# A change to a kernel

A Trainium2 kernel in raw Bass. Each change is traced through the code before it is run; then its result is given, and at the end why.

## The inputs

From the reference program:

~~~python
D_MODEL = 1024
BATCH = 1
SEQ = 256
DEPTH = 1
MIX_WIDTH = D_MODEL
MLSTM_WIDTH = MIX_WIDTH // 2
MLSTM_HEADS = 4
MLSTM_HEAD_DIM = MLSTM_WIDTH // MLSTM_HEADS
MLSTM_CHUNK = 128
MLSTM_M_INIT = -1e30
HYENA_WIDTH = MIX_WIDTH - MLSTM_WIDTH
HYENA_GROUPS = 4
HYENA_GROUP_DIM = HYENA_WIDTH // HYENA_GROUPS
HYENA_ORDER = 2
HYENA_DIRS = 2
HYENA_BANDS = 16
HYENA_EMB_DIM = 1 + 2 * HYENA_BANDS
HYENA_FILTER_HIDDEN = 64
HYENA_WINDOW_SHIFT = 0.05
HYENA_SLOW_DECAY = -math.log(1e-2) / 1.5
HYENA_FAST_DECAY = -math.log(1e-2) / 0.3
SHORT_CONV = 3
N_GATE_COLS = 4 * MLSTM_HEADS
PROJ_COLS = 4 * MLSTM_WIDTH + N_GATE_COLS + (HYENA_ORDER + 1) * HYENA_WIDTH
N_EXPERTS = 16
EC_CAPACITY_FACTOR = 2
EXPERT_FF = 2 * D_MODEL
RMS_EPS = 1e-6
DEPTH_2 = 2
CTX_LEN = 256
GRID_W = 64
HEAD_DIM = 64
NA_HEADS = 6
NA_WIN_ROWS = 8
NA_WIN_COLS = 16
GLA_HEADS = 4
GLA_DK = 32
GLA_DV = 64
GLA_RANK = 16
GLA_GATE_NORM = 16.0
GLA_CHUNK = 64
GQA_Q_HEADS = 6
GQA_KV_HEADS = 2
Q_BLOCK = 128
def setup_inputs(seed=0):
    out = dict(first_inputs(seed))
    for name, value in second_inputs(seed + 1).items():
        if name != "x":
            out[name + "_2"] = value
    return out
def setup_inputs(seed=0):
    import zlib
    import numpy as np
    out = dict(_drawn_inputs(seed))
    spreads = {}
    factors = {'g_mix': 4.938,
     'conv_qk_b': 23.071,
     'mlstm_norm_g': 8.0,
     'hy_freq': 3.54,
     'hyena_norm_g': 5.263,
     'g_ffn': 3.836,
     'g_final': 3.102,
     'ctx_2': 4.089,
     'b_ada_2': 5.517,
     'na_rpb_2': 64.0,
     'gla_wa2_2': 6.03,
     'gla_ba_2': 57.158,
     'gla_norm_w_2': 8.0,
     'gqa_qnorm_w_2': 8.0,
     'gqa_knorm_w_2': 8.0}
    for name, (base, spread) in spreads.items():
        noise = np.random.default_rng([zlib.crc32(name.encode()), seed]).standard_normal(out[name].shape)
        drawn = base * np.exp(spread * noise) if base else spread * noise
        out[name] = jnp.asarray(drawn.astype(out[name].dtype))
    for name, factor in factors.items():
        out[name] = (out[name] * factor).astype(out[name].dtype)
    return out
~~~

## The kernel

This version passes the check below. Parts that the changes do not touch are left out, as marked.

~~~python
from contextlib import ExitStack
import concourse.bass as bass
from concourse import mybir
import numpy as np
ALU = mybir.AluOpType
ACT = mybir.ActivationFunctionType
AX = mybir.AxisListType
F32 = mybir.dt.float32
P = 128
D = 1024
KD = D // P
T = 256
# ... lines 13 to 16 left out
NE = 16
# ... lines 18 to 24 left out
ALPHA = 4.0 ** 0.25
NB = 8
ALL_BANKS = tuple(range(NB))
# ... lines 28 to 31 left out
X, C = 0, 1
# ... lines 33 to 41 left out
    at, out = 0, {}
# ... lines 43 to 113 left out
def build(nc, I, out):
    ctx = ExitStack()
    with ctx:
        def sb(name, shape):
            return ctx.enter_context(nc.sbuf_tensor(name, shape, F32))
        def sem(name):
            return ctx.enter_context(nc.semaphore(name))
# ... lines 121 to 127 left out
        XC = sb("XC", [P, KD, 2 * T])
        xT = XC[:, :, 0:T]
        arena = sb("arena", [P, 28700])
        def at(start, *shape):
            n = int(np.prod(shape))
            v = arena[:, start:start + n]
            if len(shape) == 2:
                v = v.rearrange("p (a b) -> p a b", b=shape[1])
            if len(shape) == 3:
                v = v.rearrange("p (a b c) -> p a b c", b=shape[1], c=shape[2])
            return v
        def pc(name, j=0, n=1):
            a = pcol[name][0] + j
            return par[:, a:a + n]
        def tb(name):
            return tab[:, slice(*tcol[name])]
        ident, ones = tb("ident"), tb("ones")
# ... lines 145 to 151 left out
        def KS(o, which, n, k=1):
# ... lines 153 to 169 left out
        T1 = at(23600, 8 * T)
# ... lines 171 to 176 left out
        rs = at(27328, T)
# ... lines 178 to 196 left out
        htok = at(2048, TT, D)
# ... lines 198 to 204 left out
        ysb = at(26112, D)
# ... lines 206 to 212 left out
        wa2 = at(1408, 4, P).rearrange("p (l d) x -> p l d x", l=2)
        mod2 = mod2early
# ... lines 215 to 220 stand in the diff
        gav = at(5248, 6, P)
        mu, rs2 = at(6016, T), at(6272, T)
        sga = at(6016, 2, 2 * T)
        nak, gak, nav = at(12288, 3, 3 * T), at(14592, 2, 3 * T), at(16128, 6, 384)
        naq, gaq, glqk, glv = at(18432, 3, T), at(19200, 3, T), at(19968, 2, T), at(20480, 2, T)
# ... lines 226 to 228 left out
        HID = at(18432, 22, T)
        gsq = at(6016, 2, T)
        grt = at(6528, 2, T)
        khat, ktok = at(22272, 2, T), at(22784, 4, P)
        WW = at(24064, 42, 64)
# ... lines 234 to 240 stand in the diff
        og = [og_x, at(17920, 2, T)]
        AB2 = [at(9216, 2, T), at(21760, 2, T)]
# ... lines 243 to 249 left out
        PT = [[XC[:, 4 * e:4 * e + 4, T:2 * T] for e in range(2)], [U[:, 4 * e:4 * e + 4, :] for e in range(2)]]
# ... lines 251 to 255 left out
        ps = [ctx.enter_context(nc.psum_tensor(f"ps{b}", [P, 512], F32)) for b in range(NB)]
        full = [sem(f"full{b}") for b in range(NB)]
        free = [sem(f"free{b}") for b in range(NB)]
        place = {}
        turn_of, uses = {}, [0] * NB
        def open_bank(pe, name, banks=ALL_BANKS):
            assert name not in place, name
            n = turn_of[banks] = turn_of.get(banks, -1) + 1
            b = banks[n % len(banks)]
            use = uses[b]
            uses[b] += 1
            place[name] = (b, use)
            if use:
                pe.wait_ge(free[b], use)
            return ps[b]
        def close_bank(ins, name):
            ins.then_inc(full[place[name][0]], 1)
        def read_bank(eng, name):
            b, use = place[name]
            eng.wait_ge(full[b], use + 1)
            return ps[b]
        def chain(eng, own):
# ... lines 278 to 281 left out
            def step(ins, sem=None, frees=None):
                if frees is not None:
                    b, use = place[frees]
                    sem, value = free[b], use + 1
                else:
                    sem = sem or own
                    value = count(sem)
                ins.then_inc(sem, 1)
                eng.wait_ge(sem, value)
            def tell(sem):
                count(sem)
                eng.sem_inc(sem, 1)
# ... lines 294 to 298 left out
        landed = [sem(f"landed{i}") for i in range(LANES)]
# ... lines 300 to 321 stand in the diff
        sg_ready, hid_done, hdt_ready = sem("gate_silu_ready"), sem("hidden_done"), sem("hidden_by_feature")
# ... lines 323 to 332 left out
        (ab_ready, u_ready, lr_ready, zb_ready, abs_ready, log_ready, sums_ready, gsq_ready, gsqrt_ready,
         groot_ready, gnorm_ready, nm_ready, pe_ready, pn_ready, pt_ready, res_ready,
# ... lines 335 to 340 stand in the diff
            return w.rearrange("(k p) n -> p k n", p=P)[:, :, a:a + n]
# ... lines 342 to 346 left out
        stream = [(f"ada{j}", ada_slot(w_ada, j)) for j in range(5)]
        for j, (n, a) in enumerate((("q", 0), ("k", 512), ("v", 1024), ("o", 1536), ("x1", 2064), ("x2", 2576), ("z", 3088))):
            stream += [(n, cols(w_in, a, 512)), (f"ada{5 + j}", ada_slot(w_ada, 5 + j))]
        stream += [(f"ada0_{j}", ada_slot(I["w_ada_2"][0], j)) for j in range(12)]
        late = [(f"ada1_{j}", ada_slot(I["w_ada_2"][1], j)) for j in range(12)]
        stream += late[:6] + [(f"out{j}", cols(w_out, 512 * j, 512)) for j in range(2)] + late[6:]
        n_before = len(stream)
        GROUPS = NE // 4
        UNITS = 8
        def second(l, st):
# ... lines 357 to 359 left out
            part = {n: cols(wi, a, w) for n, a, w in
                    (("gl_g", 1664, 288), ("gl_lr", 1920, 32), ("gl_qkv", 1152, 512), ("gl_kv", 1280, 384), ("ga_q", 1952, 384),
                     ("ga_kv", 2336, 256), ("na_q", 0, 384), ("na_k", 384, 384), ("na_v", 768, 384))}
# ... lines 363 to 384 left out
        for stage, name in (("gla1", "gl_kv"), ("gqa_kv1", "ga_kv"), ("na_k1", "na_k"), ("na_v1", "na_v")):
# ... lines 386 to 388 left out
        for g in range(GROUPS):
# ... lines 390 to 393 left out
        for s, (kind, i) in enumerate(STEPS):
            if kind == "down":
                g = i // 8
                w = I["w_down"][0, 4 * g:4 * g + 4].rearrange("e (f p) n -> p f e n", p=P)
                stream += [(f"down{g}_{f}", w[:, f]) for f in (2 * (i % 8), 2 * (i % 8) + 1)]
            else:
                e = i // 2
                w = I["w_" + kind][0, e].rearrange("(k p) n -> p k n", p=P)
                stream += [(f"{kind}{e}_{h}", w[:, 2 * h:2 * h + 2, :]) for h in (2 * (i % 2), 2 * (i % 2) + 1)]
            if s in CTX_AT:
                stream += CTX_STAGES[CTX_AT[s]][1]
# ... lines 405 to 411 stand in the diff
            def run(s):
# ... lines 413 to 421 left out
        place_of, after = [], []
        top = 0
        for n, (name, src) in enumerate(stream):
# ... lines 425 to 451 left out
        def pe_second(pe, take, release, release_with):
# ... lines 453 to 459 left out
            def project(item, spec, banks, parts=1, st=None, turn=None, kt=KD):
                held = {}
                for h in range(parts):
                    w = take(item if parts == 1 else item[:-2] + "ab"[h] + item[-2:])
                    for name, regions in spec:
                        if h == 0:
                            held[name] = open_bank(pe, name, banks)
                        for r, (rows_, region) in enumerate(regions):
                            last = all(r2[1] <= rows_[0] or rows_[1] <= r2[0] for r2, _ in regions[r + 1:])
                            for kk in range(kt // parts):
                                k = h * (kt // parts) + kk
                                if turn is not None and name == spec[0][0] and r == 0:
                                    pe.wait_ge(u_ready[st], KD * turn + k + 1)
# ... lines 473 to 480 left out
            def whole(parts):
                for _ in parts:
                    assert False
# ... lines 484 to 525 left out
            def na_qk(name, N, banks, parts=1):
                spec = [(f"na_{name}0{N}", [features(0, 0), features(T, P)]), (f"na_{name}1{N}", [features(0, 2 * P)])]
                return project(f"na_{name}{N}", spec, banks, parts)
            def na_v(N, banks, parts=1):
# ... lines 530 to 595 left out
                b = open_bank(pe, "gls" + N, banks)
                close_bank(mm(b[:], tb2("half64"), gsq.rearrange("p c t -> p (c t)"), start=True, stop=True), "gls" + N)
# ... lines 598 to 604 stand in the diff
                N, bk = "c0", CTX_BANKS
                def parts(stage, work):
# ... lines 607 to 620 left out
                yield from parts("na_q", na_qk("q", N, bk, 2))
                yield "na_q"
                yield from parts("na_k", na_qk("k", N, bk, 2))
# ... lines 624 to 645 left out
                def turn(n):
# ... lines 647 to 680 left out
                def mean(r):
                    b = open_bank(pe, f"lm{r}{N}", bk)
                    for k in range(KD):
                        pe.wait_ge(res_ready[C], KD * r + k + 1)
                        m = mm(b[:, 0:T], ones, XC[:, k, T:2 * T], start=(k == 0), stop=(k == KD - 1))
                    close_bank(m, f"lm{r}{N}")
# ... lines 687 to 695 left out
                pe.wait_ge(hj_ready[C], 11)
                b = [open_bank(pe, f"fr{i}_{N}", bk) for i in range(4)]
                for j in range(11):
# ... lines 699 to 708 left out
                    else:
                        release_with(f"fr3_{N}")
                    yield f"fr{j}"
                mean(1)
                yield "mean1"
                variance(C, 1, 0, N, bk)
                yield "var1"
                N = "c1"
                whole(gates(C, 1, N, bk, 2))
# ... lines 718 to 724 left out
                yield from parts("na_k1", na_qk("k", N, bk, 2))
                head_roots(C, N, bk, 1, 3)
                yield "na_k1"
                keys_turned(1, N, bk)
                yield from parts("na_v1", na_v(N, bk, 2))
# ... lines 730 to 737 stand in the diff
                whole(gqa_q(N, bk))
                for n in range(3):
                    level(n, X, 1 + l, N, GLA_BANKS)
                whole(gqa_kv(N, bk))
                for n in range(3, 6):
# ... lines 743 to 749 stand in the diff
                head_roots(X, N, bk, 0, 2 * l + 1)
                head_roots(X, N, bk, 1, 2 * l + 2)
                gla_out(X, 1 + l, N, bk)
                whole(na_v(N, bk))
# ... lines 754 to 781 left out
                def turn(n):
# ... lines 783 to 798 left out
                for j in range(NU // 4):
                    if 4 * j + 4 < NU:
                        scores(j + 1)
                    turn(4 * j)
                    turn(4 * j + 1)
                    if j:
                        values(j - 1)
                    turn(4 * j + 2)
                    turn(4 * j + 3)
# ... lines 808 to 814 stand in the diff
                    if k == KD - 1:
                        close_bank(m, name)
                def tile(b, w, c, src, turn=None, kt=KD):
                    for k in range(kt):
                        if turn is not None:
                            pe.wait_ge(u_ready[X], KD * turn + k + 1)
                        m = mm(b, w[:, k, c:c + P], src[:, k, :], start=(k == 0), stop=(k == kt - 1))
                    return m
                for m_ in range(KD):
                    if m_ % 4 == 0:
                        w = take(f"wo{m_ // 4}{N}")
                    b = open_bank(pe, f"wo{m_}_{N}")
                    close_bank(tile(b[:, 0:T], w, P * (m_ % 4), oT[X]), f"wo{m_}_{N}")
                    if m_ % 4 == 3:
# ... lines 829 to 841 stand in the diff
                for m_ in range(KD):
                    w = take(f"fo{m_}{N}")
                    b = open_bank(pe, f"fo{m_}_{N}")
                    close_bank(tile(b[:, 0:T], w, 0, HID, kt=22), f"fo{m_}_{N}")
# ... lines 846 to 853 stand in the diff
        def _(pe):
            mm = nc.tensor.matmul
            taken = [0]
            def take(name):
                n = taken[0]
                assert stream[n][0] == name, (stream[n][0], name)
                taken[0] += 1
                pe.wait_ge(landed[n % LANES], landing[n])
                return slot(n, stream[n][1])
            def release(ins):
                ins.then_inc(drained, 1)
                freed.append((drained, 1 + sum(s is drained for s, _ in freed)))
            def release_with(name):
                b, use = place[name]
                freed.append((full[b], use + 1))
# ... lines 869 to 905 left out
            def sums(name, src, count):
                pe.wait_ge(sq_ready, count)
                b = open_bank(pe, name, MIX_BANKS)
                for k in range(KD):
                    m = mm(b[:, 0:T], ones, src[:, k, :], start=(k == 0), stop=(k == KD - 1))
                close_bank(m, name)
# ... lines 912 to 916 left out
            pe.wait_ge(hid_ready, 1)
# ... lines 918 to 920 left out
            pe.wait_ge(hid_ready, 2)
# ... lines 922 to 931 left out
            for o in range(2):
                pe.wait_ge(ks_ready, 2 * (o + 1))
# ... lines 934 to 946 left out
            T1v = T1.rearrange("p (a b) -> p a b", b=T)
# ... lines 948 to 980 left out
            for t in range(TT):
                for d in range(2):
                    o = b[:, 8 * t + 4 * d:8 * t + 4 * d + 4]
                    whole = (t == 1) == (d == 0)
# ... lines 985 to 1160 left out
            for s, (kind, i) in enumerate(STEPS):
# ... lines 1162 to 1177 left out
                    down(g, 2 * p, dn)
                    down(g, 2 * p + 1, dn)
# ... lines 1180 to 1186 stand in the diff
            def a(out_, in_, f, **kw):
                return nc.scalar.activation(out_, in_, f, **kw)
            def a_rows(name, j):
# ... lines 1190 to 1195 left out
                step(a(stages[name][:, j % 2, :], b[:], ACT.Copy), frees=f"row_{name}{j}")
# ... lines 1197 to 1199 left out
            for i in range(2):
# ... lines 1201 to 1203 left out
                step(a((hid, hid2)[i][0:64, :], hid2[0:64, :], ACT.Sin), hid_ready)
# ... lines 1205 to 1215 left out
            def root(name, out_, n, k):
                read_bank(act, name)
                step(a(out_, ps[place[name][0]][:, 0:n], ACT.Sqrt, scale=1.0 / D, bias=tb("eps")), frees=name)
                tell(root_ready)
# ... lines 1220 to 1230 left out
            act.wait_ge(g_ready, 1)
# ... lines 1232 to 1284 left out
        def act_moe(act, step, tell, ada2, context):
            a = nc.scalar.activation
            def root(name):
                b = read_bank(act, name)
                step(a(rs, b[:, 0:T], ACT.Sqrt, scale=1.0 / D, bias=tb("eps")), frees=name)
                tell(root_ready)
# ... lines 1291 to 1300 left out
            for k in range(KD):
                b = read_bank(act, f"xs{k}")
                step(a(xs[:, k, :], b[:], ACT.Copy), frees=f"xs{k}")
                tell(xs_ready)
            for g2 in range(2):
                b = read_bank(act, f"ct{g2}")
                step(a(CT[:, 2 * g2:2 * g2 + 2, :], b[:].rearrange("p (a b) -> p a b", a=2), ACT.Copy), frees=f"ct{g2}")
                tell(ct_ready)
            def silu(e):
                for u in range(2):
                    b = read_bank(act, f"gu{e}{u}")
                    step(a(hidm[u], b[:, 0:T], ACT.Silu), sg_ready)
            def by_feature(e):
                b = read_bank(act, f"hd{e}")
                step(a(hdT[:, e % 4].rearrange("p f s -> p (f s)"), b[:], ACT.Copy), frees=f"hd{e}")
# ... lines 1316 to 1318 left out
            for s, (kind, i) in enumerate(STEPS):
# ... lines 1320 to 1322 left out
                    silu(i // 2)
# ... lines 1324 to 1330 stand in the diff
            T1v = T1.rearrange("p (a b) -> p a b", b=T)
            if k != 1:
                step(tt(T1v, src, src, ALU.mult), sq_ready)
            if k == 3:
                read_bank(dve, "col_ada0_2")
            step(stt(out=A1, in0=scale, scalar=1.0, in1=gain, op0=ALU.add, op1=ALU.mult))
            dve.wait_ge(root_ready, k)
            step(v.reciprocal(rs, rs))
            for j in range(KD):
                step(stt(out=hT[:, j, :], in0=src[:, j, :], scalar=A1[:, j:j + 1], in1=rs, op0=ALU.mult, op1=ALU.mult))
                step(ts(hT[:, j, :], hT[:, j, :], shift[:, j:j + 1], None, ALU.add))
            tell(h_ready)
        def dve_mixers(dve, step, tell):
            v = nc.vector
            tt, ts, stt = v.tensor_tensor, v.tensor_scalar, v.scalar_tensor_tensor
            def turned(name, j):
                b = read_bank(dve, f"col_{name}{j}")
                if name == "ada":
                    step(tt(mod[:, 16 * j:16 * j + 16].rearrange("p (g i) -> p g i", i=4), b[:, 0:16].rearrange("p (i g) -> p g i", g=4),
                            pc("b_ada", 16 * j, 16).rearrange("p (g i) -> p g i", i=4), ALU.add), frees=f"col_{name}{j}")
# ... lines 1351 to 1362 left out
            for i in range(2):
                b = read_bank(dve, f"hid{i + 1}")
                if i:
                    ada1()
                    dve.wait_ge(hid_ready, 1)
# ... lines 1368 to 1404 left out
            T1v = T1.rearrange("p (a b) -> p a b", b=T)
# ... lines 1406 to 1434 left out
            dve.wait_ge(g_ln, 1)
# ... lines 1436 to 1557 left out
            dve.wait_ge(root_ready, 2)
# ... lines 1559 to 1571 left out
        def dve_moe(dve, step, tell, ada2, context):
            v = nc.vector
            tt, ts, stt = v.tensor_tensor, v.tensor_scalar, v.scalar_tensor_tensor
# ... lines 1575 to 1601 left out
            for t in range(TT):
                step(ts(sel[:, t].rearrange("p e s -> p (e s)"), which[:], tb("token")[:, t:t + 1], None, ALU.is_equal), frees="best0" if t else None)
            tell(sel_ready)
# ... lines 1605 to 1616 stand in the diff
            ctx_stage = stages_of(context())
            for s, (kind, i) in enumerate(STEPS):
# ... lines 1619 to 1625 left out
                elif kind == "gate" and g and i % UNITS < 4:
                    added(g - 1, i % UNITS)
                elif kind == "down" and i % 8 == 7:
                    for n in range(2):
                        b = read_bank(dve, f"dn{g}{n}")
# ... lines 1631 to 1641 stand in the diff
                step(stt(out=xT[:, j, :], in0=xT[:, j, :], scalar=pc("g_final", j), in1=rs, op0=ALU.mult, op1=ALU.mult), x3_ready)
        def act_second(act, step, tell):
            a = nc.scalar.activation
            def evac(name, dst, f=ACT.Copy, o=0, n=2 * T, width=P, frees=True, **kw):
# ... lines 1646 to 1650 left out
            def modulate(st, k):
                step(a(U[:, k, :], ctx_x[st][:, k, :], ACT.Identity, scale=A2[st][:, k:k + 1], bias=B2[st][:, k:k + 1]), u_ready[st])
            def gates(st, l, N):
                evac("gl_lr" + N, gllr[0:32, :], n=T, width=32)
                tell(lr_ready[st])
                if st == X or l == 0:
                    evac("gl_g" + N, glg, ACT.Silu)
            def gla(st, l, N):
                if st == X or l == 0:
                    evac("gl_qk" + N, glqk[:, 0, :], n=T, frees=False, scale=32 ** -0.5)
# ... lines 1661 to 1683 left out
            def head_roots(st, N, q):
                c, n = ((0, 3), (3, 2))[q]
                b = read_bank(act, f"gn{q}{N}")
                step(a(grow[st][0:64, c:c + n, :], b[0:64, 0:P * n].rearrange("p (c t) -> p c t", c=n), ACT.Sqrt,
                       scale=1 / 64, bias=tb("eps")[0:64]), frees=f"gn{q}{N}")
                tell(gsqrt_ready[st])
            def na_q(N):
                evac("na_q0" + N, naq[:, 0:2, :], scale=0.125)
                evac("na_q1" + N, naq[:, 2, :], n=T, scale=0.125)
            def na_k(st, l, N):
                evac("na_k0" + N, nak[:, 0:2, kslice(st, l)])
                evac("na_k1" + N, nak[:, 2, kslice(st, l)], n=T)
            def na_v(st, l, N):
# ... lines 1697 to 1699 left out
            def key_decays(l):
                act.wait_ge(sums_ready[C], l + 1)
                for d in range(2):
                    b = B[C + l][:, d, :]
                    step(a(khat[:, d, :], b, ACT.Exp, scale=-1.0, bias=b[:, T - 1:T] if d == 0 else b[:, 0:1]))
# ... lines 1705 to 1715 left out
            def gla_squares(st, run):
                act.wait_ge(og_ready, run + 1)
                step(a(gsq, og[st], ACT.Square), osq_ready)
            def gla_roots(st, N):
# ... lines 1720 to 1730 stand in the diff
            def remodulate(st, l, r):
                for k in range(KD):
                    act.wait_ge(xhat_ready[st], KD * (2 * l + r) + k + 1)
                    modulate(st, k)
            def context():
                N = "c0"
                act.wait_ge(ab_ready[C], 1)
# ... lines 1738 to 1783 left out
                def soft(n):
# ... lines 1785 to 1787 left out
                    for e in range(2):
                        step(a(Prc[:, n % 2, e, :], b[:, T * e:T * e + T], ACT.Exp, scale=1.0 if kind == "na" else 0.125,
                               bias=nmc[:, n % 2, e:e + 1], accum_out=smc[:, n % 2, e:e + 1]), frees=f"sc{n}{N}" if e else None)
# ... lines 1791 to 1809 left out
                for j in range(6):
                    yield f"fa{j}_a"
                    for i in range(2 if j < 5 else 1):
                        x = 2 * j + i
                        if x >= 2:
                            act.wait_ge(hj_ready[C], x - 1)
# ... lines 1816 to 1849 left out
            def latent(l):
# ... lines 1851 to 1867 left out
                for n in range(5, 8):
# ... lines 1869 to 1875 stand in the diff
                gla_roots(X, N)
                def soft(n):
# ... lines 1878 to 1880 left out
                    step(a(Pr[n % 8], b[:], ACT.Exp, scale=1.0 if kind == "na" else 0.125,
                           bias=nm[:, n % 8:n % 8 + 1], accum_out=sm[:, n % 8:n % 8 + 1]), frees=f"sc{n}{N}")
# ... lines 1883 to 1900 left out
                    turned(n + 3)
# ... lines 1902 to 1908 stand in the diff
                    tell(sga_ready[X])
                centred_squares(X, l, 1, N)
                norm_root(X, l, 1, N)
# ... lines 1912 to 1918 stand in the diff
            return context, first_modulation, latent
        def dve_second(dve, step, tell):
            v = nc.vector
            tt, ts, stt = v.tensor_tensor, v.tensor_scalar, v.scalar_tensor_tensor
            def enlarge(st):
                for k in range(KD):
                    dve.wait_ge(u_ready[st], k + 1)
                    x = ctx_x[st][:, k, :]
                    step(ts(x, x, ALPHA, None, ALU.mult))
            def gate_sums(st, l):
# ... lines 1929 to 1931 left out
                step(stt(out=AB2[st], in0=la[i], scalar=-1.0, in1=la[i], op0=ALU.mult, op1=ALU.max), abs_ready[st])
                dve.wait_ge(log_ready[st], l + 1)
                step(stt(out=la[i], in0=la[i], scalar=0.0, in1=AB2[st], op0=ALU.min, op1=ALU.subtract))
                step(ts(la[i], la[i], 1 / 16, None, ALU.mult))
# ... lines 1936 to 1945 left out
            def head_normed(st, l, N, q):
                ks = kslice(st, l)
# ... lines 1948 to 1985 left out
            def diagonal_blocks(st, run, N):
                for h in range(4):
# ... lines 1988 to 1992 left out
                    step(v.tensor_reduce(lr, lv.rearrange("p t (v x) -> p t x v", v=6), AX.X, ALU.add))
# ... lines 1994 to 2003 left out
            def gla_normed(st, run, l):
                dve.wait_ge(oroot_ready, run + 1)
                step(v.reciprocal(grt, grt))
                step(stt(out=og[st], in0=og[st], scalar=pc(f"gla_norm_{l}"), in1=grt, op0=ALU.mult, op1=ALU.mult))
                step(tt(oT[st][:, 3:5, :], og[st], glg, ALU.mult))
            def residual(st, l, name, m, o, gate, last):
                b = read_bank(dve, name)
                x = ctx_x[st][:, m, :]
# ... lines 2012 to 2029 stand in the diff
                step(v.reciprocal(rs2, rs2))
                for m in range(KD):
                    x = ctx_x[st][:, m, :]
                    step(stt(out=x, in0=x, scalar=pc(f"ln{r + 1}_g_{l}", m), in1=rs2, op0=ALU.mult, op1=ALU.mult), xhat_ready[st])
            def carried(st, l, r):
                n = 2 * l + r
                for m in range(KD):
                    x = ctx_x[st][:, m, :]
                    dve.wait_ge(u_ready[st], KD * (n + 1) + m + 1)
                    step(ts(x, x, ALPHA, AB_[st][:, m:m + 1], ALU.mult, ALU.add))
            def context():
                N = "c0"
                step(ts(A2[C], mod2[:, 0, 8:16, C], 1.0, None, ALU.add))
                step(v.tensor_copy(B2[C], mod2[:, 0, 0:8, C]), ab_ready[C])
# ... lines 2044 to 2120 left out
                for j in range(6):
                    for n in ("fa{}_a", "fa{}", "fb{}_a"):
                        yield n.format(j)
                    for i in range(2 if j < 5 else 1):
                        x = 2 * j + i
                        dve.wait_ge(sga_ready[C], x + 1)
# ... lines 2127 to 2154 left out
                state(1, N)
                yield "state1"
# ... lines 2157 to 2162 stand in the diff
                    level(n, X, 1 + l)
                dve.wait_ge(qe_exp, l + 1)
# ... lines 2165 to 2175 left out
                def largest(n):
# ... lines 2177 to 2180 left out
                    step(ts(m, m, -1.0 if kind == "na" else -0.125, None, ALU.mult), nm_ready[X])
# ... lines 2182 to 2185 left out
                def output(j):
                    kind, hp, _, _ = UNITS2[4 * j]
                    b = read_bank(dve, f"ov{j}{N}")
                    step(v.tensor_copy(oT[X][:, (0 if kind == "na" else 5) + hp, :], b[:, 0:T]), frees=f"ov{j}{N}")
                for j in range(NU // 4 + 1):
# ... lines 2191 to 2200 left out
                    if n < NU:
                        inverted(n + 2)
# ... lines 2203 to 2224 stand in the diff
                        x = xT[:, m, :]
                        step(ts(x, x, pc(f"ln2_b_{l}", m), None, ALU.add))
                    tell(out_ready)
            return context, latent
        def pool_mixers(pool, step, tell):
# ... lines 2230 to 2233 left out
            for m in range(12):
                pool.wait_ge(hx_evac, m // 4 + 1)
                x, y, tmp = hxc[:, m, :], hxp[:, m, :], at(12312, T)
                step(g.tensor_scalar(x, y[:, 0:T], pc("conv_hy_w", m), pc("conv_hy_b", m), ALU.mult, ALU.add))
                for j in (1, 2):
                    step(g.tensor_scalar(tmp, y[:, j:j + T], pc("conv_hy_w", 12 * j + m), None, ALU.mult))
                    step(g.tensor_tensor(x, x, tmp, ALU.add))
# ... lines 2241 to 2282 left out
        def _(sp):
# ... lines 2284 to 2289 left out
            sp.dma_start(xT, I["xT"].rearrange("(k p) t -> p k t", p=P)).then_inc(s_x, 16)
# ... lines 2291 to 2309 left out
            for n in range(n_before, len(stream)):
                if n == n_before + 4:
                    sp.wait_ge(xs_ready, 8)
                    sp.wait_ge(ct_ready, 2)
# ... lines 2314 to 2320 stand in the diff
                    else:
# ... lines 2322 to 2327 left out
            sp.dma_start(out.rearrange("(k p) t -> p k t", p=P), xT).then_inc(s_out, 16)
# ... lines 2329 to 2372 left out
~~~

## The check

Each version is built for the chip and then run in the instruction-level simulator with its race detector on. The run must end, and the outputs must be finite and agree with the reference within bounds. A version can fail by a data race, a semaphore race, a deadlock, NaN or inf, wrong values, a read of memory that it has not written, or a refusal by the build. The simulator fills memory that was never written with NaN and refuses most reads of bytes that still belong to an earlier tile. The race detector takes semaphore waits and drains, with what follows from them, as order. Queue order serves between TensorE's matmuls and transposes, except in the row-tile case below; on another engine it does not order a compute instruction's write after an earlier compute instruction's read, whatever the distance. It also counts as data races, when nothing orders them, two engines on one PSUM bank and 32-partition quadrant, reads included; two matmuls from different row tiles of one tiling mode into one bank and quadrant; and two Pool instructions in which different Q7 cores both read or both write the same 16 partitions, the cores being counted from each operand's start partition. A wait on an engine's compute instruction covers its earlier compute instructions. Most reads of SBUF or PSUM bytes last written under another tensor's name are refused, padding included.

## Change 1, to the kernel above

~~~diff
--- before.py
+++ after.py
@@ -215,6 +215,10 @@
         A2, B2, AB_ = ([at(1920 + 8 * (2 * i + s), 8) for s in range(2)] for i in range(3))
         nm, sm = at(1984, 8), at(1992, 8)
         nmc, smc = at(1976, 2, 2), at(1980, 2, 2)
+        RAW = T + 2
+        raw = at(9200, KD, RAW)
+        rawt = at(7152, 4, T)
+        GA, cc = at(2000, 8), at(2008, 4)
         ctx_x = [XC[:, :, 0:T], XC[:, :, T:2 * T]]
         U = at(2176, KD, T)
         S0 = [at(4224 + 512 * l, 2, T) for l in range(2)]
@@ -234,7 +238,7 @@
         def tabs(start, *shape):
             v = tab[:, start:start + int(np.prod(shape))]
             return v.rearrange("p (a b) -> p a b", b=shape[1]) if len(shape) == 2 else v
-        oT = [at(7168, KD, T), tabs(800, KD, T)]
+        oT = [at(7152, KD, T), tabs(800, KD, T)]
         la_x, B_x, og_x, qe = (tabs(800 + 512 * i, 2, T) for i in range(4))
         la = [la_x, at(16896, 2, T), at(18432, 2, T)]
         B = [B_x, at(17408, 2, T), at(18944, 2, T)]
@@ -300,22 +304,21 @@
         drained = sem("slots_drained")
         act_own, dve_own, pool_own = sem("act_step"), sem("dve_step"), sem("pool_step")
         pad_ready = sem("pads_ready")
-        hid_ready, hid2_ready = sem("hid_ready"), sem("hid2_ready")
+        hid_ready = sem("hid_ready")
         arg_ready = sem("sine_argument_ready")
         win_ready, win_used = sem("window_ready"), sem("window_used")
-        ks_ready, kspec_ready = sem("filters_ready"), sem("filter_spectra_ready")
+        ks_ready = sem("filters_ready")
         sq_ready, root_ready, h_ready = sem("squares_ready"), sem("roots_ready"), sem("h_ready")
         qk_evac, hx_evac, o_evac = sem("qk_evacuated"), sem("hx_evacuated"), sem("o_gate_ready")
         v_ready = sem("v_ready")
         conv_ready, qk_ready = sem("qk_convolved"), sem("qk_ready")
         z_ready, zt_ready, y_ready = sem("z_ready"), sem("z_by_token_ready"), sem("y_spectrum_ready")
-        g_ready, g_exp, g_ln = sem("gates_ready"), sem("gates_exp"), sem("gates_log")
+        g_ready, g_ln = sem("gates_ready"), sem("gates_log")
         lf_ready, diag_ready = sem("log_forget_ready"), sem("diagonals_ready")
         mx_ready, em_ready = sem("max_ready"), sem("exp_minus_max_ready")
         e_arg, e_ready, p_ready = sem("decay_argument"), sem("decay_ready"), sem("weights_ready")
         hs_ready, ss_ready, hn_ready = sem("h_summed"), sem("head_squares"), sem("h_normed")
         ym_ready, yh_ready = sem("y_mlstm_ready"), sem("y_hyena_ready")
-        x1_ready = sem("x_mixed")
         lg_max, lg_exp, aff_ready, best_ready = sem("logit_max"), sem("logit_exp"), sem("affinity_ready"), sem("best_by_expert")
         ht_ready, sel_ready = sem("h_by_token"), sem("selection_ready")
         xs_ready, ct_ready = sem("chosen_ready"), sem("combine_ready")
@@ -335,6 +338,8 @@
          mu_ready, cen_ready, csq_ready, lroot_ready, xhat_ready, sga_ready, hj_ready) = (
             [sem(n + "_x"), sem(n + "_ctx")] for n in names.split())
         ww_ready, sums_inverted = sem("bias_masked"), sem("softmax_sums_inverted")
+        raw_cols, raw_ready = sem("raw_columns_ready"), sem("raw_operand_ready")
+        raw_gate = sem("raw_gate_ready")
         qe_exp, qe_ready = sem("query_decay_exp"), sem("queries_decayed")
         x3_ready, row_ready, hc_ready = sem("x_first_block"), sem("modulation_row_ready"), sem("hyena_convolved")
         def cols(w, a, n):
@@ -405,7 +410,7 @@
         n_moe = len(stream)
         for l in range(2):
             part = second(l, X)
-            stream += part("gl_g", "gl_qkv", "ga_q", "ga_kv", "na_q", "na_k", "na_v", "wo0", "wo1")
+            stream += part("na_q", "gl_g", "gl_qkv", "ga_q", "ga_kv", "na_k", "na_v", "wo0", "wo1")
             stream += part(*[f"fi{j}" for j in range(11)], *[f"fo{m}" for m in range(KD)])
         def stages_of(engine):
             done = []
@@ -598,7 +603,7 @@
             def variance(st, r, l, N, banks):
                 b = open_bank(pe, f"lv{r}{N}", banks)
                 for k in range(KD):
-                    pe.wait_ge(csq_ready[st], KD * (2 * l + r) + k + 1)
+                    pe.wait_ge(csq_ready[st], KD * (2 * l + r + (st == X)) + k + 1)
                     m = mm(b[:, 0:T], ones, U[:, k, :], start=(k == 0), stop=(k == KD - 1))
                 close_bank(m, f"lv{r}{N}")
             def context():
@@ -730,8 +735,34 @@
                 yield "na_v1"
                 state(1, N, bk)
                 yield "state1"
+            def raw_tile(name, w, c, turn, ks=range(KD)):
+                b = ps[place[name][0]] if ks[0] else open_bank(pe, name)
+                for k in ks:
+                    pe.wait_ge(raw_ready, KD * turn + k + 1)
+                    m = mm(b[:, 0:RAW], w[:, k, c:c + P], raw[:, k, :], start=(k == 0), stop=(k == KD - 1))
+                if k == KD - 1:
+                    close_bank(m, name)
+            def raw_queries(l, mean=None):
+                w = take(f"na_qx{l}")
+                raw_tile(f"rq0x{l}", w, 0, 2 * l, range(4))
+                if mean:
+                    mean(1, KD - 1)
+                raw_tile(f"rq0x{l}", w, 0, 2 * l, range(4, KD))
+                if mean is None:
+                    b = open_bank(pe, "ssf")
+                    for k in range(KD):
+                        pe.wait_ge(csq_ready[X], k + 1)
+                        m = mm(b[:, 0:T], ones, T1[:, T * k:T * k + T], start=(k == 0), stop=(k == KD - 1))
+                    close_bank(m, "ssf")
+                raw_tile(f"rq1x{l}", w, P, 2 * l)
+                if mean:
+                    variance(X, 1, l - 1, f"x{l - 1}", ALL_BANKS)
+                raw_tile(f"rq2x{l}", w, 2 * P, 2 * l)
+                release_with(f"rq2x{l}")
             def latent(l):
                 N, bk = f"x{l}", MAIN_BANKS
+                if l == 0:
+                    raw_queries(0)
                 whole(gates(X, l, N, bk, 2 * l))
                 forget_gates(X, l, N, bk)
                 whole(gla(X, l, N, bk))
@@ -743,7 +774,6 @@
                     level(n, X, 1 + l, N, GLA_BANKS)
                 head_sums(X, N, bk, 0, 3 * l + 2)
                 head_sums(X, N, bk, 1, 3 * l + 3)
-                whole(na_qk("q", N, bk))
                 for n in range(6, 9):
                     level(n, X, 1 + l, N, GLA_BANKS)
                 whole(na_qk("k", N, bk))
@@ -808,7 +838,7 @@
                 values(NU // 4 - 1)
                 pe.wait_ge(o_ready, l + 2)
                 def mean(r, k):
-                    pe.wait_ge(res_ready[X], KD * (2 * l + r) + k + 1)
+                    pe.wait_ge(res_ready[X], KD * (2 * l + r + 1) + k + 1)
                     name = f"lm{r}{N}"
                     b = ps[place[name][0]] if k else open_bank(pe, name)
                     m = mm(b[:, 0:T], ones, xT[:, k, :], start=(k == 0), stop=(k == KD - 1))
@@ -829,13 +859,20 @@
                         release_with(f"wo{m_}_{N}")
                     if m_:
                         mean(0, m_ - 1)
+                w = take(f"fi0{N}")
+                raw_tile(f"ra0{N}", w, 0, 2 * l + 1, range(4))
                 mean(0, KD - 1)
+                raw_tile(f"ra0{N}", w, 0, 2 * l + 1, range(4, KD))
+                raw_tile(f"ra1{N}", w, P, 2 * l + 1)
                 variance(X, 0, l, N, ALL_BANKS)
-                for j in range(11):
+                raw_tile(f"rb0{N}", w, T, 2 * l + 1)
+                raw_tile(f"rb1{N}", w, T + P, 2 * l + 1)
+                release_with(f"rb1{N}")
+                for j in range(1, 11):
                     w = take(f"fi{j}{N}")
                     for x, kind in enumerate(("fa", "fb")):
                         b = open_bank(pe, f"{kind}{j}_{N}")
-                        tile(b[:, 0:T], w, T * x, U, 2 * l + 1 if j + x == 0 else None)
+                        tile(b[:, 0:T], w, T * x, U, 2 * l + 1 if j == 1 and x == 0 else None)
                         close_bank(tile(b[:, T:2 * T], w, T * x + P, U), f"{kind}{j}_{N}")
                     release_with(f"fb{j}_{N}")
                 pe.wait_ge(hj_ready[X], 11 * (l + 1))
@@ -846,8 +883,11 @@
                     release_with(f"fo{m_}_{N}")
                     if m_:
                         mean(1, m_ - 1)
-                mean(1, KD - 1)
-                variance(X, 1, l, N, ALL_BANKS)
+                if l == 0:
+                    raw_queries(1, mean)
+                else:
+                    mean(1, KD - 1)
+                    variance(X, 1, l, N, ALL_BANKS)
             return context, latent
         block = ctx.enter_context(nc.Block())
         @block.tensor
@@ -1180,7 +1220,6 @@
                 ctx_stage(s)
             for r in range(4):
                 combine(GROUPS - 1, r, ALL_BANKS)
-            sums("ssf", T1v, 3)
             for l in range(2):
                 latent(l)
         def act_mixers(act, step, tell):
@@ -1324,7 +1363,6 @@
                 elif kind == "down" and i % 8 == 0:
                     by_feature(i // 2 + 3)
                 ctx_stage(s)
-            root("ssf")
         def modulated(dve, step, tell, gain, scale, shift, k, src):
             v = nc.vector
             tt, ts, stt = v.tensor_tensor, v.tensor_scalar, v.scalar_tensor_tensor
@@ -1605,12 +1643,14 @@
             for t in range(TT):
                 step(tt(selg[:, t].rearrange("p e s -> p (e s)"), sel[:, t].rearrange("p e s -> p (e s)"), gate[:], ALU.mult), frees="best1" if t else None)
             tell(sel_ready)
-            def added(g, r):
+            def added(g, r, sem=None):
                 b = read_bank(dve, f"cb{g}{r}")
                 for x in range(2):
                     m = 2 * r + x
                     step(stt(out=xT[:, m, :], in0=b[:, T * x:T * x + T], scalar=mod[:, 40 + m:41 + m], in1=xT[:, m, :],
                              op0=ALU.mult, op1=ALU.add), frees=f"cb{g}{r}" if x else None)
+                    if sem:
+                        tell(sem)
             dve.wait_ge(s_x, 32)
             dve.wait_ge(xs_ready, 8)
             dve.wait_ge(ct_ready, 2)
@@ -1631,11 +1671,13 @@
                         step(v.tensor_copy(ysb[:, W * n:W * n + W], b[:]), frees=f"dn{g}{n}")
                         tell(y_evac)
                 ctx_stage(s)
+            step(ts(A2[X], mod2[:, 0, 8:16, X], 1.0, None, ALU.add))
+            step(v.tensor_copy(B2[X], mod2[:, 0, 0:8, X]))
+            step(tt(GA, A2[X], pc("g_final", 0, 8), ALU.mult))
+            step(v.memset(raw[:, :, T], 0.0))
+            step(v.tensor_copy(raw[:, :, T + 1], B2[X]), raw_cols)
             for r in range(4):
-                added(GROUPS - 1, r)
-            step(tt(T1.rearrange("p (a b) -> p a b", b=T), xT, xT, ALU.mult), sq_ready)
-            step(ts(A2[X], mod2[:, 0, 8:16, X], 1.0, None, ALU.add))
-            step(v.tensor_copy(B2[X], mod2[:, 0, 0:8, X]), ab_ready[X])
+                added(GROUPS - 1, r, res_ready[X])
             dve.wait_ge(root_ready, 4)
             step(v.reciprocal(rs, rs))
             for j in range(KD):
@@ -1720,11 +1762,19 @@
                 evac("gls" + N, grt, ACT.Sqrt, scale=1 / 64, bias=tb("eps"))
                 tell(oroot_ready)
             def centred_squares(st, l, r, N):
+                if st == X and 2 * l + r < 3:
+                    for m in range(KD):
+                        raw_operand(2 * l + r + 1, m)
                 evac(f"lm{r}{N}", mu, n=T, scale=1.0 / D)
                 tell(mu_ready[st])
                 for k in range(KD):
                     act.wait_ge(cen_ready[st], KD * (2 * l + r) + k + 1)
                     step(a(U[:, k, :], ctx_x[st][:, k, :], ACT.Square), csq_ready[st])
+            def raw_operand(turn, m):
+                act.wait_ge(res_ready[X], KD * turn + m + 1)
+                if m == 0:
+                    act.wait_ge(raw_cols, turn + 1)
+                step(a(raw[:, m, 0:T], xT[:, m, :], ACT.Copy, scale=GA[:, m:m + 1]), raw_ready)
             def norm_root(st, l, r, N):
                 evac(f"lv{r}{N}", rs2, ACT.Sqrt, n=T, scale=1.0 / D, bias=tb("ln_eps"))
                 tell(lroot_ready[st])
@@ -1869,7 +1919,6 @@
                     level(n, X, 1 + l)
                 for q in range(2):
                     head_roots(X, N, q)
-                na_q(N)
                 na_k(X, l, N)
                 gla_squares(X, 1 + l)
                 na_v(X, l, N)
@@ -1902,7 +1951,11 @@
                 centred_squares(X, l, 0, N)
                 norm_root(X, l, 0, N)
                 remodulate(X, l, 0)
-                for j in range(11):
+                for i in range(2):
+                    act.wait_ge(raw_gate, 2 * l + i + 1)
+                    step(a(sga[:, 0, T * i:T * i + T], rawt[:, i, :], ACT.Silu, bias=cc[:, i:i + 1]))
+                tell(sga_ready[X])
+                for j in range(1, 11):
                     if j >= 2:
                         act.wait_ge(hj_ready[X], 11 * l + j - 1)
                     evac(f"fa{j}_{N}", sga[:, j % 2, :], ACT.Silu)
@@ -1912,7 +1965,12 @@
                 if l == 0:
                     remodulate(X, l, 1)
             def first_modulation():
-                act.wait_ge(ab_ready[X], 1)
+                for m in range(KD):
+                    raw_operand(0, m)
+                    step(a(T1[:, T * m:T * m + T], xT[:, m, :], ACT.Square), csq_ready[X])
+                b = read_bank(act, "ssf")
+                step(a(rs, b[:, 0:T], ACT.Sqrt, scale=1.0 / D, bias=tb("eps")), frees="ssf")
+                tell(root_ready)
                 for k in range(KD):
                     act.wait_ge(x3_ready, k + 1)
                     modulate(X, k)
@@ -2012,18 +2070,50 @@
                 step(stt(out=x, in0=b[:, o:o + T], scalar=mod2[:, l, gate + m, st:st + 1], in1=x, op0=ALU.mult, op1=ALU.add),
                      frees=name if last else None)
                 tell(res_ready[st])
+            def ahead_of(st, l, r):
+                bias = pc(f"ln{r + 1}_b_{l}", 0, 8)
+                ahead, base = (l, 24) if r == 0 else (l + 1, 0)
+                step(ts(A2[st], mod2[:, ahead, base + 8:base + 16, st], 1.0, None, ALU.add))
+                step(tt(B2[st], A2[st], bias, ALU.mult))
+                step(tt(B2[st], B2[st], mod2[:, ahead, base:base + 8, st], ALU.add))
+                step(ts(AB_[st], bias, ALPHA, None, ALU.mult))
+            def raw_columns(l, r):
+                ahead_of(X, l, r)
+                step(tt(GA, A2[X], pc(f"ln{r + 1}_g_{l}", 0, 8), ALU.mult))
+                step(ts(raw[:, :, T], GA, -1.0, None, ALU.mult))
+                step(v.tensor_copy(raw[:, :, T + 1], B2[X]), raw_cols)
+            def raw_value(name, i, scale, shift=None):
+                b = read_bank(dve, name)
+                t = rawt[:, i, :]
+                if shift is None:
+                    step(tt(t, b[:, 0:T], scale, ALU.mult))
+                else:
+                    step(stt(out=t, in0=shift, scalar=b[:, T:T + 1], in1=b[:, 0:T], op0=ALU.mult, op1=ALU.add))
+                    step(tt(t, t, scale, ALU.mult))
+                return b, t
+            def raw_queries(l, scale, shift=None):
+                for i in range(3):
+                    b, t = raw_value(f"rq{i}x{l}", i, scale, shift)
+                    step(ts(naq[:, i, :], t, b[:, T + 1:T + 2], 0.125, ALU.add, ALU.mult), frees=f"rq{i}x{l}")
+            def raw_hidden(l, N):
+                for i in range(2):
+                    b, t = raw_value(f"ra{i}{N}", i, rs2, mu)
+                    step(v.tensor_copy(cc[:, i:i + 1], b[:, T + 1:T + 2]), frees=f"ra{i}{N}")
+                    tell(raw_gate)
+                for i in range(2):
+                    b, t = raw_value(f"rb{i}{N}", 2 + i, rs2, mu)
+                    if i == 0:
+                        dve.wait_ge(sga_ready[X], 11 * l + 1)
+                    step(stt(out=HID[:, i, :], in0=t, scalar=b[:, T + 1:T + 2], in1=sga[:, 0, T * i:T * i + T], op0=ALU.add, op1=ALU.mult),
+                         frees=f"rb{i}{N}")
+                tell(hj_ready[X])
             def centre(st, l, r):
                 dve.wait_ge(mu_ready[st], 2 * l + r + 1)
                 for m in range(KD):
                     x = ctx_x[st][:, m, :]
                     step(tt(x, x, mu, ALU.subtract), cen_ready[st])
-                if 2 * l + r < 3:
-                    bias = pc(f"ln{r + 1}_b_{l}", 0, 8)
-                    ahead, base = (l, 24) if r == 0 else (l + 1, 0)
-                    step(ts(A2[st], mod2[:, ahead, base + 8:base + 16, st], 1.0, None, ALU.add))
-                    step(tt(B2[st], A2[st], bias, ALU.mult))
-                    step(tt(B2[st], B2[st], mod2[:, ahead, base:base + 8, st], ALU.add))
-                    step(ts(AB_[st], bias, ALPHA, None, ALU.mult))
+                if st == C:
+                    ahead_of(st, l, r)
             def normed(st, l, r):
                 n = 2 * l + r
                 dve.wait_ge(lroot_ready[st], n + 1)
@@ -2157,6 +2247,7 @@
             def latent(l):
                 N = f"x{l}"
                 if l == 0:
+                    raw_queries(0, rs)
                     enlarge(X)
                 gate_sums(X, l)
                 for n in range(3):
@@ -2203,22 +2294,27 @@
                         inverted(n + 3)
                 output(NU // 4 - 1)
                 tell(o_ready)
+                raw_columns(l, 0)
                 for m in range(KD):
                     residual(X, l, f"wo{m}_{N}", m, 0, 16, True)
                 centre(X, l, 0)
                 normed(X, l, 0)
+                raw_hidden(l, N)
                 carried(X, l, 0)
-                for j in range(11):
+                for j in range(1, 11):
                     dve.wait_ge(sga_ready[X], 11 * l + j + 1)
                     b = read_bank(dve, f"fb{j}_{N}")
                     step(tt(HID[:, 2 * j:2 * j + 2, :], sga[:, j % 2, :].rearrange("p (i t) -> p i t", i=2),
                             b[:].rearrange("p (i t) -> p i t", i=2), ALU.mult), frees=f"fb{j}_{N}")
                     tell(hj_ready[X])
+                if l == 0:
+                    raw_columns(l, 1)
                 for m in range(KD):
                     residual(X, l, f"fo{m}_{N}", m, 0, 40, True)
                 centre(X, l, 1)
                 normed(X, l, 1)
                 if l == 0:
+                    raw_queries(1, rs2, mu)
                     carried(X, l, 1)
                 else:
                     for m in range(KD):
@@ -2314,7 +2410,7 @@
                     sp.dma_start(arena[:, 0:n_tab2], I["tables2"]).then_inc(s_tab2, 16)
                     sp.dma_start(wa2[0:32], I["gla_wa2"]).then_inc(s_tab2, 16)
                     sp.dma_start(tab[:, 2 * P:2 * P + n_tab3], I["tables3"]).then_inc(s_tab2, 16)
-                if stream[n][0] in ("na_qx0", "gl_gx1"):
+                if stream[n][0] in ("ga_kvx0", "na_qx1"):
                     l = int(stream[n][0][-1])
                     if l == 0:
                         sp.wait_ge(x3_ready, KD)
~~~

### Trace

1. The diff, hunk by hunk.
 - Layout: `RAW` = 258, `raw` = arena 9200..11264, `rawt` = 7152..8176, `GA` = 2000..2008, `cc` = 2008..2012. `oT[X]` moves from 7168 to 7152, giving 7152..9200.
 - Semaphores: `hid2_ready`, `kspec_ready`, `g_exp`, `x1_ready` go; `raw_cols`, `raw_ready`, `raw_gate` come.
 - Stream: `na_q` becomes the first item of each latent layer.
 - PE: `variance` and `mean` for X wait 8 higher; `raw_tile` and `raw_queries` are added; `ssf` moves there; `fi0` goes through four raw tiles; `na_qk("q")` leaves `latent`.
 - ACT: `root("ssf")` moves to `first_modulation`; `raw_operand` is added; `na_q(N)` goes; two Silu calls on `rawt` replace the j = 0 evacuation.
 - DVE: `added` can signal `res_ready[X]`; A2/B2/AB_ are made earlier by `ahead_of`; `raw_columns`, `raw_value`, `raw_queries`, `raw_hidden` are added.
 - SP: the two trigger names change.

2. Does anything still use a removed semaphore? The printed lines do not name the four again; the omitted ones are undecided. `sq_ready` loses its last increment together with the `sums("ssf", T1v, 3)` that waited for it.

3. Counts of `res_ready[X]`: `added(GROUPS - 1, r, res_ready[X])` tells twice for each r, 8 in all. The mean of l=0, r=0, k=0 waits for 8*(0+1)+0+1 = 9, the first residual. The last, l=1, r=1, k=7, waits for 8*4+8 = 40, which is 8 + 32. `csq_ready[X]` gains 8 squares in `first_modulation`; `variance` adds `(st == X)`, so its first wait is 9. Both agree.

4. `raw_cols` goes to 1 in `dve_moe`, then 2, 3, 4 for (l,r) = (0,0), (0,1), (1,0). `raw_operand` waits for `turn + 1` with turns 0..3, so the values match. PE waits for `raw_ready` 8*turn+k+1, and ACT has waited for the columns at m = 0, so columns T and T+1 reach PE ordered through ACT.

5. Could the start deadlock? DVE adds the MoE output; ACT makes raw operands and squares; PE runs rq0, `ssf`, rq1, rq2; ACT takes the root and tells `root_ready`; DVE reaches `dve.wait_ge(root_ready, 4)`, then signals `x3_ready`. PE needs only `na_qx0`, which SP now issues before `ga_kvx0`, where it waits for `x3_ready`. No cycle shows. What SP waits for at `na_qx1` stands in omitted lines, but `gl_gx1` held the same position after `fo7x0`.

6. Does `raw` lie on live bytes? `AB2[X] = at(9216, 2, T)` overlaps it. `gate_sums(X, 0)` writes AB2 after DVE has read `rq2x0`, whose closing matmul is past all reads of raw. Turn 1 is written after attention, and DVE had waited for `log_ready` before that, so ACT's read of AB2 is past. The MoE owner of 9200..11264 is in omitted lines and is left undecided.

7. Are A2, B2, AB_ rewritten too early? `raw_columns(0, 0)` follows `enlarge`, which waits `u_ready[st], k + 1` for every k, so ACT's first modulation is done. `raw_columns(0, 1)` follows `carried(X, 0, 0)`, which waits for `u_ready` up to 16 and has itself read AB_. That closes. `GA` is read by ACT before `raw_ready`, which PE awaits before closing banks DVE reads, so its rewrite is ordered too.

8. Is `rawt` free? It shares 7152..8176 with `oT[X]`. In `raw_hidden` DVE has already read all eight `wo` banks, so PE's reads of oT are complete.

9. Now the buffers read in `raw_hidden`. DVE runs `b, t = raw_value(f"ra{i}{N}", i, rs2, mu)`, that is, `in0=shift` reads `mu`, then `step(tt(t, t, scale, ALU.mult))` reads `rs2`. The layout has `mu, rs2 = at(6016, T), at(6272, T)` and `sga = at(6016, 2, 2 * T)`. So `sga[:, 0, :]` is words 6016..6528: its first half is exactly `mu`, its second exactly `rs2`.

10. Does a wait keep ACT's writes to `sga` behind DVE's reads of `mu` and `rs2`? ACT runs `act.wait_ge(raw_gate, 2 * l + i + 1)` and then writes `sga[:, 0, T * i:T * i + T]`. At l = 0, i = 0, ACT needs `raw_gate` = 1. DVE does that `tell(raw_gate)` after `ra0`, and goes on to `ra1`, reading mu at 6016..6272 and rs2 at 6272..6528. ACT may at the same moment write Silu of rawt 0 into 6016..6272. Its next instruction needs `raw_gate` = 2, told after `ra1`, and writes 6272..6528 while DVE's `rb0` reads mu and rs2.

11. Might an ACT delay order them? Before the Silu, ACT runs `remodulate(X, l, 0)`, waiting for `xhat_ready`, which comes from `normed`, before `raw_hidden`. That gives nothing later than `raw_gate`. DVE's only wait on `sga_ready` in `raw_hidden`, `11 * l + 1`, is at `if i == 0` after `raw_value` of rb0 has already read both buffers, and it orders DVE after ACT, not ACT after DVE. In rb0's case the values read can already be Silu outputs; rb1 certainly reads mu and rs2 after that wait, when both hold Silu outputs. So besides the race, rb1 is computed as (rb1 + silu * column) * silu.

12. Did the old order have this? The old first write of `sga` was the evacuation of `fa0`, behind PE reading U modulated from xhat, which follows DVE's last use of mu and rs2 in `centre` and `normed`. The new reads of mu and rs2 come later than that point. The Trainium skill's overview calls unsynced concurrent access to one memory by independent engines a real hazard.

13. Remaining places: `raw_queries(1, rs2, mu)` reads mu and rs2 after the second norm, when no `sga` write follows until the next layer. `raw_tile` writes 258 fp32 columns, within the 512 of one bank. Splitting `ra0` round `mean(0, KD - 1)` uses a different bank, since both are open. All DVE operations on PSUM read one PSUM tensor each, which the PSUM page of the Trainium skill allows.

14. Weighing: the counts, bank turns and raw operand order hold on the printed lines. The overlap of `sga[:, 0, :]` with `mu` and `rs2` is unordered from the first trip of `raw_hidden` on every schedule, as the only ACT gate is told before DVE's later reads. Wrong values in rb1 also follow, but they would be seen only at the output; the race detector should speak first. The forecast is a data race in SBUF between ACT's Silu and DVE's `raw_value`.

Verdict before the run: it fails with a data race (chance of passing: 4 in 100).

### Result

The version failed with a data race.

~~~text
RaceCondition: Single-core race (core 0)
WRITE(arena) without proper synchronization with prior op READ(arena) which is DVE instruction #847, but this WRITE is only synchronized with DVE instructions through #846.
Prior Instruction I-13261 : DVE TensorScalarPtr wait:S[full2]>=53 out=[dt.float32@arena_set+7408:[[28700, 128], [1, 256]]] in=[dt.float32@arena_set+6016:[[28700, 128], [1, 256]], dt.float32@ps2_set+256:[[512, 128], [1, 1]], dt.float32@ps2_set:[[512, 128], [1, 256]]] op0=AluOpType.mult reverse0=False op1=AluOpType.add reverse1=False apply_transpose=False is_tensor_scalar_addr=False is_scalar_tensor_tensor=True is_tensor_tensor_scan=False negate_second_output=False  update:S[dve_step]++1
Current Instruction I-10366 : ACT Activation wait:S[raw_gate_ready]>=1 out=[dt.float32@arena_set+6016:[[28700, 128], [1, 256]]] in=[dt.float32@arena_set+7152:[[28700, 128], [1, 256]], dt.float32@arena_set+2008:[[28700, 128], [1, 1]], 1, 0] func=ActivationFunctionType.Silu  update:S[act_step]++1
~~~

## Trying a fix

Step 10 found this: DVE instruction #847 (I-13261) is the `ra1` read of `mu` at 6016, writing `rawt[:, 1, :]` at 7408. ACT's I-10366 writes `sga` at 6016 after `raw_gate_ready` 1, which covers DVE only through #846.

~~~diff
--- before.py
+++ after.py
@@ -1952,6 +1952,6 @@
                 norm_root(X, l, 0, N)
                 remodulate(X, l, 0)
+                act.wait_ge(raw_gate, l + 1)
                 for i in range(2):
-                    act.wait_ge(raw_gate, 2 * l + i + 1)
                     step(a(sga[:, 0, T * i:T * i + T], rawt[:, i, :], ACT.Silu, bias=cc[:, i:i + 1]))
                 tell(sga_ready[X])
@@ -2100,9 +2100,8 @@
                     b, t = raw_value(f"ra{i}{N}", i, rs2, mu)
                     step(v.tensor_copy(cc[:, i:i + 1], b[:, T + 1:T + 2]), frees=f"ra{i}{N}")
-                    tell(raw_gate)
-                for i in range(2):
-                    b, t = raw_value(f"rb{i}{N}", 2 + i, rs2, mu)
-                    if i == 0:
-                        dve.wait_ge(sga_ready[X], 11 * l + 1)
+                held = [raw_value(f"rb{i}{N}", 2 + i, rs2, mu) for i in range(2)]
+                tell(raw_gate)
+                dve.wait_ge(sga_ready[X], 11 * l + 1)
+                for i, (b, t) in enumerate(held):
                     step(stt(out=HID[:, i, :], in0=t, scalar=b[:, T + 1:T + 2], in1=sga[:, 0, T * i:T * i + T], op0=ALU.add, op1=ALU.mult),
                          frees=f"rb{i}{N}")
~~~

All four raw values now go into their own quarters of `rawt` before one `raw_gate` increment per layer, so every read of `mu` and `rs2` precedes both Silu writes and `rb1` gets true statistics. PE closes `rb0` and `rb1` without needing that gate, so no cycle appears. `sga_ready` and `hj_ready` keep their counts. The remaining risk is in left-out lines, chiefly SP's wait at `na_qx1` and later owners of `raw`. Chance of passing: 77 in 100.

The patched version passed the check.

The run confirms that the patched version passes; it was not run on a chip. The patch cures the fault: every raw value is made before the single `raw_gate` increment of each layer. It gives up the chance for ACT's first Silu to run beside DVE's work on `ra1` and on the raw value of `rb0`. Free words outside 6016 to 6528 for the two Silu outputs should also remove this overlap; which words are free rests partly on left-out lines. The forecast's risk about SP's wait and later owners of `raw` rested on left-out lines. The two hunks were run only together.

## Why change 1 failed

The rule comes from the check's text and the message: a write must be ordered, by waits or drains and what follows from them, after the other engine's earlier read, and a signal told partway through the reads covers only those before it. Before the change, the path through `U` that step 12 gives put the first `sga` write behind the last use of the statistics.

A chip would be harmed: the Trainium skill's overview has engines unsynchronised without semaphores, and by the code `rb1` reads `mu` and `rs2` after both are overwritten on any schedule (not run).

The trace in hindsight. The forecast was right. Steps 9 and 10, which hold, decided it: the shared words 6016 to 6528 and the gate told after `ra0`. The counts recompute: `mean` waits 9 to 40, `variance` starts at 9, and `raw_cols` 1 to 4 suits turns 0 to 3.

The second fault of step 11, `rb1` computed from Silu outputs, is absent from the patched version too, since both of the `rb` values are made before the Silu may write.

Steps 2, 5 and 6 left points to omitted lines: the four removed semaphores, SP's wait at `na_qx1`, and the MoE owner of `raw`. The patched version, which keeps those lines, settles them for the checker only.

To carry over. When a change makes a later stage read a buffer again, list every buffer laid over its words and check that the next write to them is ordered after the new last read, and not only after a signal told partway through the reads.
